# A change to a kernel

A Trainium2 kernel in Tile for eight cores. Each change is traced through the code before it is run; then its result is given, and at the end why.

## The inputs

From the reference program:

~~~python
D_MODEL = 1024
BATCH = 1
SEQ = 512
DEPTH = 2
GRID_W = 64
CTX_LEN = 256
N_MIXERS = 4
NORM_EPS = 1e-6
ROPE_THETA = 10000.0
HEAD_DIM = 64
BLOCK = 128
NEG_INF = -1e30
DIFF_HEADS = D_MODEL // (2 * HEAD_DIM)
DIFF_V_DIM = 2 * HEAD_DIM
DIFF_QK_WIDTH = 2 * DIFF_HEADS * HEAD_DIM
DIFF_V_WIDTH = DIFF_HEADS * DIFF_V_DIM
SHORT_CONV_W = 3
WIN_Q_HEADS = D_MODEL // HEAD_DIM
WIN_KV_HEADS = 4
WIN_GROUP = WIN_Q_HEADS // WIN_KV_HEADS
WINDOW = 128
SPAN = BLOCK + 2 * WINDOW
CONF_CONV_W = 31
D_FF = -(-(8 * D_MODEL) // (3 * 256)) * 256
kernel_name = "hybrid_interleaved_diffusion_block"
_drawn_inputs = setup_float32
def setup_float32(seed: int = 0) -> dict:
    key = jax.random.key(0)
    keys = iter(jax.random.split(key, 48))
    def nrm(shape, std):
        return jax.random.normal(next(keys), shape, jnp.float32) * std
    def gain(shape):
        return 1.0 + nrm(shape, 0.05)
    d = D_MODEL
    n_a, n_b, n_c, n_d = (_n_layers_of(k) for k in range(N_MIXERS))
    return {
        "x": nrm((BATCH, SEQ, d), 1.0),
        "c": nrm((BATCH, d), 1.0),
        "ctx": nrm((BATCH, CTX_LEN, d), 1.0),
        "c_ctx": nrm((d,), 1.0),
        "ada_w": nrm((DEPTH, d, 6 * d), 0.5 * d ** -0.5),
        "ada_b": nrm((DEPTH, 6 * d), 0.02),
        "norm1": gain((DEPTH, d)),
        "norm2": gain((DEPTH, d)),
        "ffn_w_gate_up": nrm((DEPTH, d, 2 * D_FF), d ** -0.5),
        "ffn_w_down": nrm((DEPTH, D_FF, d), D_FF ** -0.5),
        "diff_w_qkv": nrm((n_a, d, 2 * DIFF_QK_WIDTH + DIFF_V_WIDTH), d ** -0.5),
        "diff_w_o": nrm((n_a, DIFF_V_WIDTH, d), DIFF_V_WIDTH ** -0.5),
        "diff_q_norm": gain((n_a, HEAD_DIM)),
        "diff_k_norm": gain((n_a, HEAD_DIM)),
        "diff_lam_q1": nrm((n_a, HEAD_DIM), 0.1),
        "diff_lam_k1": nrm((n_a, HEAD_DIM), 0.1),
        "diff_lam_q2": nrm((n_a, HEAD_DIM), 0.1),
        "diff_lam_k2": nrm((n_a, HEAD_DIM), 0.1),
        "diff_subln": gain((n_a, DIFF_V_DIM)),
        "sc_w_in": nrm((n_b, d, 3 * d), d ** -0.5),
        "sc_conv_w": nrm((n_b, SHORT_CONV_W, d), SHORT_CONV_W ** -0.5),
        "sc_w_out": nrm((n_b, d, d), d ** -0.5),
        "win_w_qkv": nrm((n_c, d, (WIN_Q_HEADS + 2 * WIN_KV_HEADS) * HEAD_DIM), d ** -0.5),
        "win_w_o": nrm((n_c, d, d), d ** -0.5),
        "win_q_norm": gain((n_c, HEAD_DIM)),
        "win_k_norm": gain((n_c, HEAD_DIM)),
        "win_sink": nrm((n_c, WIN_Q_HEADS), 0.5),
        "cf_w_pw1": nrm((n_d, d, 2 * d), d ** -0.5),
        "cf_b_pw1": nrm((n_d, 2 * d), 0.01),
        "cf_dw_w": nrm((n_d, CONF_CONV_W, d), CONF_CONV_W ** -0.5),
        "cf_dw_b": nrm((n_d, d), 0.01),
        "cf_ln_g": gain((n_d, d)),
        "cf_ln_b": nrm((n_d, d), 0.01),
        "cf_w_pw2": nrm((n_d, d, d), d ** -0.5),
        "cf_b_pw2": nrm((n_d, d), 0.01),
    }
def setup_float32(seed=0):
    import zlib
    import numpy as np
    out = dict(_drawn_inputs(seed))
    spreads = {}
    factors = {'diff_q_norm': 8.0,
     'diff_k_norm': 8.0,
     'diff_lam_q1': 200.0,
     'diff_lam_k1': 3.383,
     'diff_lam_q2': 3.51,
     'diff_subln': 4.124,
     'norm2': 3.703}
    for name, (base, spread) in spreads.items():
        noise = np.random.default_rng([zlib.crc32(name.encode()), seed]).standard_normal(out[name].shape)
        drawn = base * np.exp(spread * noise) if base else spread * noise
        out[name] = jnp.asarray(drawn.astype(out[name].dtype))
    for name, factor in factors.items():
        out[name] = (out[name] * factor).astype(out[name].dtype)
    return out
def setup_inputs():
    return {k: jnp.asarray(v).astype(jnp.bfloat16) for k, v in setup_float32(0).items()}
~~~

## The kernel

This version passes the check below. Parts that the changes do not touch are left out, as marked.

~~~python
from contextlib import ExitStack
import math
import numpy as np
import ml_dtypes
import concourse.bass as bass
from concourse import mybir
BF = mybir.dt.bfloat16
F32 = mybir.dt.float32
HF = mybir.dt.float16
ACT = mybir.ActivationFunctionType
ALU = mybir.AluOpType
AX = mybir.AxisListType
ENG = mybir.EngineType
NOSYNC = mybir.DependencyInfo(mybir.DependencyClass.NoSync, mybir.DependencyReason.DATA)
SYNC = mybir.DependencyInfo(mybir.DependencyClass.Sync, mybir.DependencyReason.DATA)
P = 128
NC = 8
GROUPS = [list(range(NC))]
EPS = 1e-6
LAM_INIT = 0.2
TAB_LE = "natural_log_exp_and_others"
TAB_SILU = "silu_and_others"
def input_shard_spec():
    return {"ffn_w_down": (None, ("core_a", "core_b", "hbm"), None)}
def _const_tables():
# ... lines 26 to 40 left out
    return m.astype(ml_dtypes.bfloat16), cs
def kernel(tc, ins, outs):
    with tc.manual_schedule(engines={ENG.PE, ENG.Activation, ENG.DVE}):
        _body(tc, ins, outs)
def _body(tc, ins, outs):
# ... lines 46 to 52 left out
    pg = es.enter_context(tc.psum_pool(name="pg", bufs=2))
    sp_cm = tc.sbuf_pool(name="sp", bufs=1)
    pools = [sp_cm.__enter__()]
    def T(shape, dt, name):
        return pools[0].tile(shape, dt, name=name, tag=name)
    def K(shape, dt, name):
        return sb.tile(shape, dt, name=name)
    def after(inst, prev, kind=NOSYNC):
        tc.add_manual_dep(inst.ins, prev.ins.name, kind, reason="order")
    gates = {}
    def gate(name, inst):
        for l in gates.get(name, ()):
            after(l, inst, SYNC)
    queue = []
    def ld(dst, src, win=None, lim=3):
        l = nc.sync.dma_start(out=dst, in_=src)
        if queue:
            after(l, queue[-1])
        if len(queue) >= lim:
            after(l, queue[-lim], SYNC)
        queue.append(l)
        if win:
            gates.setdefault(win, []).append(l)
        return l
    def kp(src):
        return src.rearrange("(k p) c -> p k c", p=P)
    nc.scalar.preload_act_table_set(TAB_LE)
    xa = T([P, 6, 1024], BF, "xa")
# ... lines 81 to 87 left out
    wqkv = T([P, 8, 384], BF, "wqkv")
    W = ins["diff_w_qkv"][0]
    xsrc = ins["x"][0].rearrange("(a p) c -> p a c", p=P)
# ... lines 91 to 94 left out
    pid = nc.sync.partition_id()
# ... lines 96 to 104 left out
    nc.gpsimd.dma_start(out=vb[17:18].rearrange("o (a c) -> o a c", a=2), in_=ins["diff_q_norm"][0:1, :].unsqueeze(1).broadcast_to([1, 2, 64]))
    nc.gpsimd.dma_start(out=vb[18:19].rearrange("o (a c) -> o a c", a=2), in_=ins["diff_k_norm"][0:1, :].unsqueeze(1).broadcast_to([1, 2, 64]))
    for j, n in enumerate(("diff_lam_q1", "diff_lam_q2", "diff_lam_k1", "diff_lam_k2")):
        nc.gpsimd.dma_start(out=vb[19 + j // 2:20 + j // 2, 64 * (j % 2):64 * (j % 2) + 64], in_=ins[n][0:1, :])
    for i in range(4):
        ld(xa[:, i:i + 1, :], xsrc[:, i:i + 1, :], lim=99 if i < 3 else 2)
    def qk_cols(j):
        for m in range(2):
            c0 = j * 128 + 64 * m
            ld(wqkv[:, :, c0:c0 + 64], kp(W[:, bass.ds(pid * 64 + (j * 1024 + m * 512), 64)]))
    qk_cols(1)
    ld(xa[:, 4:6, :], csrc)
# ... lines 117 to 125 left out
    wo = K([P, 8, 1024], BF, "wo")
    for h in range(8):
        ld(wo[:, h:h + 1, :], kp(ins["diff_w_o"][0][h * P:(h + 1) * P, :]))
    wgu, wd = [], []
    def load_gu(l, win=None):
        g = wgu[l]
        for j in range(4):
            for q in range(2):
                ld(g[:, 2 * j:2 * j + 2, q * 352:(q + 1) * 352],
                   kp(ins["ffn_w_gate_up"][l][256 * j:256 * j + 256, bass.ds(pid * 352 + q * 2816, 352)]), win)
    def load_d(l, win=None):
        for j in range(3):
            w = 96 if j == 2 else 128
            ld(wd[l][0:w, j, :], ins["ffn_w_down"][l][j * P:j * P + w, :], win)
# ... lines 140 to 144 left out
    for h in range(4):
        ld(ada1b[:, 2 * h:2 * h + 2, :], kp(ins["ada_w"][1][256 * h:256 * h + 256, bass.ds(pid * 768, 768)]))
    load_d(0)
    win = K([P, 8, 384], BF, "win")
    for j in range(3):
        for q in range(2):
            ld(win[:, 4 * q:4 * q + 4, j * 128:(j + 1) * 128], kp(ins["sc_w_in"][0][512 * q:512 * q + 512, bass.ds(pid * 128 + j * 1024, 128)]), "A")
    wout = K([P, 8, 1024], BF, "wout")
    for h in range(8):
        ld(wout[:, h:h + 1, :], kp(ins["sc_w_out"][0][h * P:(h + 1) * P, :]), "A")
    load_gu(1, "A")
    load_d(1, "B")
    ident, perm, bones, ones = (cm[:, j, :] for j in range(4))
    epst = K([P, 2], F32, "epst")
# ... lines 159 to 162 left out
    def warm(n, w=512, pw=None):
        if pw is None:
            pw = pg.tile([P, 512], F32, name="pw", tag="bk")
        for _ in range(n):
            nc.tensor.matmul(pw[:, 0:w], lhsT=zz[:, 0:P], rhs=zz[:, 0:w], start=True, stop=True)
    def gather(dst, src, pat="R p f -> S p R f"):
        with tc.collective(replica_groups=GROUPS, shared_outs=[dst], sems=1) as cc:
            (s,) = cc.sems
            inc = cc.remote_dma_broadcast_einops(dst, src, remote_sem=s, repeat=pat)
            cc.wait_inc(s, inc, acquire=[dst])
            return cc.last_trigger
    with tc.psum_pool(name="pa", bufs=6) as pa:
        def bank(name, dt=F32, shape=None, pool=None):
            return (pool or pa).tile(shape or [P, 512], dt, name=name, tag="bk")
        warm(5)
        cs = T([P, 2, 8, 64], F32, "cs")
        exps = []
# ... lines 180 to 194 left out
        nc.vector.tensor_tensor(out=cT[:].rearrange("p a k -> p (a k)"), in0=pvc[:, 0:16], in1=e16[:], op=ALU.mult)
        for dst, src in exps[0:2]:
            nc.vector.tensor_copy(dst, src)
        mA_s = T([P, 6], F32, "mA_s")
        ss = T([P, 2], F32, "ss")
        junk = T([P, 2, 1024], BF, "junk")
        nc.scalar.activation(junk[:, 0, :], own[:, 0, :], ACT.Square, accum_out=ss[:, 0:1])
        nc.vector.scalar_tensor_tensor(out=junk[:, 1, :], in0=own[:, 1, :], scalar=1.0, in1=own[:, 1, :],
                                       op0=ALU.mult, op1=ALU.mult, accum_out=ss[:, 1:2])
# ... lines 204 to 217 left out
        vaT = K([P, 112], F32, "vaT")
        nc.vector.tensor_copy(vaT[:], pv[:, 0:112])
        n1T, abT = vaT[:, 0:16], vaT[:, 16:112]
        for dst, src in exps[2:4]:
            nc.vector.tensor_copy(dst, src)
        pv2 = bank("pv2", BF, [P, 1021])
        nc.tensor.transpose(pv2[:, 0:21], vb[:], ident[0:21, 0:21])
        vbT = K([P, 21], F32, "vbT")
        nc.vector.tensor_copy(vbT[:], pv2[:, 0:21])
        vcT = K([P, 3], F32, "vcT")
        n2T = vbT[:, 0:16]
        subT, qnT, knT, cwT = vbT[:, 16:17], vbT[:, 17:18], vbT[:, 18:19], vcT[:]
# ... lines 230 to 241 left out
        S1 = T([P, 4, 2, 2], F32, "S1")
        def ab(src):
            return src.rearrange("p (r j) -> p r j", j=2).unsqueeze(3).broadcast_to([P, 4, 2, 2])
        nc.vector.tensor_tensor(out=S1[:], in0=mAv[:, 4:8], in1=ab(abT[:, 8:16]), op=ALU.add)
        nc.vector.scalar_tensor_tensor(out=S1[:], in0=S1[:], scalar=1.0, in1=ab(n1T[:, 0:8]), op0=ALU.add, op1=ALU.mult)
        nc.vector.tensor_tensor(out=sh1[:], in0=mAv[:, 0:4], in1=ab(abT[:, 0:8]), op=ALU.add)
        aT = T([P, 8, 512], HF, "aT")
        acT = T([P, 8, 256], HF, "acT")
        def modulate(k, dst, c, src):
            S, sh = S1[:, k // 2, k % 2, c:c + 1], sh1[:, k // 2, k % 2, c:c + 1]
            if k % 2 == 0:
                nc.scalar.activation(dst, src, ACT.Identity, bias=sh, scale=S)
            else:
                nc.vector.tensor_scalar(out=dst, in0=src, scalar1=S, scalar2=sh, op0=ALU.mult, op1=ALU.add)
        def flip(k):
            px = bank("px")
            for i in range(4):
                nc.tensor.matmul(px[:, i * P:(i + 1) * P], lhsT=xt[i][:, k * P:(k + 1) * P], rhs=dg[:, i, :], start=True, stop=True)
            modulate(k, aT[:, k, :], 0, px[:])
        def flipc(k):
            px = bank("px")
            for kk in range(2):
                for i in range(2):
                    o = (2 * kk + i) * P
                    nc.tensor.matmul(px[:, o:o + P], lhsT=xt[4 + i][:, (k + kk) * P:(k + kk + 1) * P], rhs=dg[:, 4 + i, :], start=True, stop=True)
            for kk in range(2):
                modulate(k + kk, acT[:, k + kk, :], 1, px[:, 256 * kk:256 * kk + 256])
        kT = T([P, 768], HF, "kT")
        qT = T([P, 512], HF, "qT")
        def head_norm1(pq, n, gain, nm):
            sq = T([P, n], BF, "sq" + nm)
            nc.scalar.activation(sq[:], pq[:, 0:n], ACT.Square)
            if nm == "c":
                return sq, None, None
            u = T([P, n], HF, "u" + nm)
            v = T([P, n], HF, "v" + nm)
            nc.vector.scalar_tensor_tensor(out=u[:], in0=pq[:, 0:n], scalar=gain, in1=cos, op0=ALU.mult, op1=ALU.mult)
            nc.vector.scalar_tensor_tensor(out=v[:], in0=pq[:, 0:n], scalar=gain, in1=sin, op0=ALU.mult, op1=ALU.mult)
            return sq, u, v
        def head_sum(n, nm, suv):
            pss = bank("pss" + nm)
            nc.tensor.matmul(pss[:, 0:n], lhsT=bones, rhs=suv[0][:], start=True, stop=True)
            return pss
        def head_r(n, nm, pss, bias):
            r = T([P, n], F32, "r" + nm)
            nc.scalar.activation(r[:], pss[:, 0:n], ACT.Ln, bias=epst[:, 0:1], scale=1.0 / 64)
            nc.scalar.activation(r[:], r[:], ACT.Exp, scale=-0.5, bias=bias)
            return r
        def head_rope(n, nm, suv):
            pr = bank("pr" + nm)
            nc.tensor.matmul(pr[:, 0:n], lhsT=ident, rhs=suv[1][:], start=True, stop=False)
            nc.tensor.matmul(pr[:, 0:n], lhsT=perm, rhs=suv[2][:], start=False, stop=True)
            return pr
        vv = T([P, 6, P], BF, "vv")
        def vproj(pvv, i, src, o):
            for k in range(8):
                nc.tensor.matmul(pvv[:, (i - o) * P:(i - o + 1) * P], lhsT=src[:, k, (i - o) * P:(i - o + 1) * P],
                                 rhs=wqkv[:, k, 256:384], start=(k == 0), stop=(k == 7))
        def kstep(pq, c0, k, src=None, n=512):
            nc.tensor.matmul(pq[:, 0:n], lhsT=wqkv[:, k, c0:c0 + 128], rhs=(src or aT)[:, k, :], start=(k == 0), stop=(k == 7))
        for k in range(6):
            flip(k)
# ... lines 304 to 308 left out
        hk = head_norm1(pqk, 512, knT, "k")
        for k in range(0, 8, 2):
            flipc(k)
        pssk = head_sum(512, "k", hk)
        prk = head_rope(512, "k", hk)
        pqq = bank("pqq", pool=pg)
        for k in range(8):
            kstep(pqq, 0, k)
        rk = head_r(512, "k", pssk, 0.0)
        nc.vector.tensor_tensor(out=kT[:, 0:512], in0=prk[:], in1=rk[:], op=ALU.mult)
        hq = head_norm1(pqq, 512, qnT, "q")
        pqc = bank("pqc", pool=pg)
        for k in range(8):
            kstep(pqc, 128, k, acT, 256)
        hc = head_norm1(pqc, 256, knT, "c")
        pssq = head_sum(512, "q", hq)
        pssc = head_sum(256, "c", hc)
        rq = head_r(512, "q", pssq, epst[:, 1:2])
        lam = K([P, 8], F32, "lam")
        lq = T([P, 2], F32, "lq")
        onef = T([P, P], F32, "onef")
# ... lines 330 to 338 left out
        def lam_ops():
            nc.vector.scalar_tensor_tensor(out=nlam, in0=lam[:, 1:2], scalar=-LAM_INIT, in1=lam[:, 0:1], op0=ALU.add, op1=ALU.subtract)
            nc.vector.scalar_tensor_tensor(out=lam[:, 3:4], in0=nlam, scalar=-1.0, in1=nlam, op0=ALU.mult, op1=ALU.max)
            nc.vector.tensor_scalar(out=lam[:, 3:4], in0=lam[:, 3:4], scalar1=1.0, scalar2=None, op0=ALU.max)
            nc.vector.reciprocal(Li, lam[:, 3:4])
            nc.vector.tensor_tensor(out=nlL, in0=nlam, in1=Li, op=ALU.mult)
            nc.vector.scalar_tensor_tensor(out=epsL, in0=Li, scalar=EPS, in1=Li, op0=ALU.mult, op1=ALU.mult)
            nc.vector.tensor_scalar(out=g08[:], in0=subT, scalar1=1.0 - LAM_INIT, scalar2=None, op0=ALU.mult)
        nc.scalar.activation(lam[:, 0:2], pl[:, 0:2], ACT.Exp)
        pvv = bank("pvv")
        vproj(pvv, 0, aT, 0)
        vproj(pvv, 1, aT, 0)
        prq = head_rope(512, "q", hq)
        nc.vector.tensor_tensor(out=qT[:], in0=prq[:], in1=rq[:], op=ALU.mult)
        rc = head_r(256, "c", pssc, 0.0)
        nc.vector.scalar_tensor_tensor(out=kT[:, 512:768], in0=pqc[:, 0:256], scalar=knT, in1=rc[:], op0=ALU.mult, op1=ALU.mult)
        vproj(pvv, 2, aT, 0)
        vproj(pvv, 3, aT, 0)
        nc.scalar.copy(vv[:, 0:4, :].rearrange("p a c -> p (a c)"), pvv[:])
        pvw = bank("pvw")
        vproj(pvw, 4, acT, 4)
        vproj(pvw, 5, acT, 4)
        nc.scalar.copy(vv[:, 4:6, :].rearrange("p a c -> p (a c)"), pvw[:, 0:256])
        lam_ops()
    oTn = K([P, 512], BF, "oTn")
    oall = K([P, 8, 64], BF, "oall")
    mB1 = K([P, 8, 6], F32, "mB1")
    nag0 = [K([P, 8, 2, 64], BF, f"nag0{q}") for q in range(4)]
    nag0r = K([P, 8, 64], F32, "nag0r")
    mod0 = K([P, 4, 8], F32, "mod0")
    S2a = K([P, 8], F32, "S2a")
    sh2a = K([P, 8], HF, "sh2a")
    h0 = K([P, 8, 64], F32, "h0")
# ... lines 372 to 374 left out
    mB_s = T([P, 4], F32, "mB_s")
    mB = K([P, 8, 4], F32, "mB")
    ro = T([P, 512], F32, "ro")
    osq = T([P, 512], BF, "osq")
    with tc.psum_pool(name="pb", bufs=2, reuse_waits="tile") as pb, tc.psum_pool(name="pb1", bufs=1, reuse_waits="tile") as pb1:
        st = {}
        def scores(i, m):
            if m == 0:
                st[i] = dict(sm=T([P, 8], F32, f"sm{i}"), dd=T([P, 2, P], BF, f"dd{i}"), e=[])
            sm = st[i]["sm"]
            S = pb.tile([P, 1024], F32, name="S", tag="S")
            for lo, hi in ((0, 512), (512, 768)):
                nc.tensor.matmul(S[:, lo:hi], lhsT=qT[64 * m:64 * m + 64, i * P:(i + 1) * P], rhs=kT[64 * m:64 * m + 64, lo:hi],
                                 start=True, stop=True)
            nc.vector.tensor_reduce(out=sm[:, m:m + 1], in_=S[:, 0:768], axis=AX.X, op=ALU.max, negate=True)
            e = T([P, 768], BF, f"e{i % 2}_{m}")
            nc.scalar.activation(e[:], S[:, 0:768], ACT.Exp, bias=sm[:, m:m + 1], scale=1.0, accum_out=sm[:, 2 + m:3 + m])
            st[i]["e"].append(e)
        def weights(i):
            sm = st[i]["sm"]
            nc.vector.reciprocal(sm[:, 4:6], sm[:, 2:4])
            for mm in range(2):
                (nc.gpsimd if mm and i < 3 else nc.vector).tensor_scalar(out=st[i]["dd"][:, mm, :], in0=ident, scalar1=sm[:, 4 + mm:5 + mm],
                                        scalar2=(Li if mm == 0 else nlL), op0=ALU.mult, op1=ALU.mult)
        def combine(i):
            pt = pb1.tile([P, 1024], F32, name="pt", tag="pt")
            for kt in range(6):
                for m in range(2):
                    nc.tensor.matmul(pt[:, kt * P:(kt + 1) * P], lhsT=st[i]["e"][m][:, kt * P:(kt + 1) * P], rhs=st[i]["dd"][:, m, :],
                                     start=(m == 0), stop=(m == 1))
            st[i]["pt"] = pt
            st[i]["at"] = T([P, 6, P], BF, f"at{i % 2}")
        def evac_a(i):
            nc.scalar.copy(st[i]["at"][:, 0:4, :].rearrange("p k q -> p (k q)"), st[i]["pt"][:, 0:512])
        def evac_v(i):
            nc.vector.tensor_copy(st[i]["at"][:, 4:6, :].rearrange("p k q -> p (k q)"), st[i]["pt"][:, 512:768])
        def fill(n, w=480):
            warm(n, w, st["pm2"][:, 512 - w:512])
        def values(i):
            if i == 0:
                st["po0"] = pg.tile([P, 512], F32, name="po", tag="bk")
            if i == 2:
                st["po1"] = pb.tile([P, 1024], F32, name="po1", tag="S")
                st["pos"] = pb.tile([P, 1024], F32, name="pos", tag="S")
            po = st["po0"][:, i * P:(i + 1) * P] if i < 2 else st["po1"][:, (i - 2) * 512:(i - 2) * 512 + P]
            for kt in range(6):
                nc.tensor.matmul(po, lhsT=vv[:, kt, :], rhs=st[i]["at"][:, kt, :], start=(kt == 0), stop=(kt == 5))
        def opart(lo, hi):
            if lo == 0:
                return st["po0"][:, 0:256], st["pos"][:, 0:256]
            i = lo // P - 2
            return st["po1"][:, 512 * i:512 * i + P], (st["pos"][:, 512:640] if i == 0 else st["pos"][:, 256:384])
        def onorm1(lo, hi):
            po, pos = opart(lo, hi)
            nc.scalar.activation(osq[:, lo:hi], po, ACT.Square)
            nc.tensor.matmul(pos, lhsT=ones, rhs=osq[:, lo:hi], start=True, stop=True)
        def onorm2(lo, hi):
            po, pos = opart(lo, hi)
            nc.scalar.activation(ro[:, lo:hi], pos, ACT.Ln, bias=epsL, scale=1.0 / 128)
            nc.scalar.activation(ro[:, lo:hi], ro[:, lo:hi], ACT.Exp, scale=-0.5)
            nc.vector.scalar_tensor_tensor(out=oTn[:, lo:hi], in0=po, scalar=g08[:, 0:1], in1=ro[:, lo:hi], op0=ALU.mult, op1=ALU.mult)
        def modpart(c):
            for j in range(2 * c, 2 * c + 2):
                for k in range(8):
                    nc.tensor.matmul(st["pm2"][:, j:j + 1], lhsT=ada1a[:, k, j * 128:(j + 1) * 128], rhs=cT[:, 0, k:k + 1],
                                     start=(k == 0), stop=(k == 7))
        st["pm2"] = pg.tile([P, 512], F32, name="pm2", tag="bk")
        scores(0, 0)
        scores(0, 1)
        pxo = pb1.tile([P, 1024], BF, name="pxo", tag="pt")
        for k in range(8):
            nc.tensor.transpose(pxo[:, k * 64:(k + 1) * 64], xo[:, k * P:(k + 1) * P], ident[0:64, 0:64])
        nc.tensor.transpose(pxo[:, 512:515], vc[:], ident[0:3, 0:3])
        nc.scalar.copy(h0[:].rearrange("p k t -> p (k t)"), pxo[:, 0:512])
        nc.scalar.copy(vcT[:], pxo[:, 512:515])
        fill(4)
        for i in range(1, 4):
            scores(i, 0)
            weights(i - 1)
            if i > 1:
                evac_v(i - 2)
            if i == 1:
                fill(2)
            if i > 1:
                values(i - 2)
            scores(i, 1)
            if i == 1:
                modpart(0)
            if i == 2:
                modpart(1)
                nc.scalar.copy(mB_s[:], st["pm2"][:, 0:4])
                gather(mB[:], mB_s[:])
            combine(i - 1)
            evac_a(i - 1)
        weights(3)
        evac_v(2)
        values(2)
        onorm1(0, 256)
        combine(3)
        onorm2(0, 256)
        onorm1(256, 384)
        evac_a(3)
        evac_v(3)
        onorm2(256, 384)
        for j in range(3):
            nc.gpsimd.tensor_scalar(out=dw[:, j, :], in0=ident, scalar1=vcT[:, j:j + 1], scalar2=1.0, op0=ALU.mult, op1=ALU.mult)
        values(3)
        onorm1(384, 512)
        onorm2(384, 512)
        nc.vector.tensor_tensor(out=mod0[:].rearrange("p b c -> p (b c)"), in0=mB[:].rearrange("p r j -> p (r j)"), in1=abT[:, 16:48], op=ALU.add)
        nc.vector.scalar_tensor_tensor(out=S2a[:], in0=mod0[:, 2, :], scalar=1.0, in1=n2T[:, 0:8], op0=ALU.add, op1=ALU.mult)
        nc.vector.tensor_copy(sh2a[:], mod0[:, 1, :])
    sp_cm.__exit__(None, None, None)
    pools[0] = es.enter_context(tc.sbuf_pool(name="sl", bufs=1, reuse_waits="tile"))
    pf = es.enter_context(tc.psum_pool(name="pf", bufs=6, reuse_waits="tile"))
    def fb(name, dt=F32, shape=None):
        return pf.tile(shape or [P, 512], dt, name=name, tag="bk")
    PAIRS = [(0, 2), (2, 4), (4, 6), (6, 8)]
    AG = "R p f -> S p R f"
    def send(dst, src, sem, a2a=False):
        kw = dict(rearrange="R p S f -> S p R f") if a2a else dict(repeat=AG)
        return box[0].remote_dma_broadcast_einops(dst, src, remote_sem=sem, **kw)
    def flat(t):
        return t[:].rearrange("p r f t -> p r (f t)")
    class Spread:
        def __init__(self, nm, h, S, dst, rdst, sems):
            self.h, self.S, self.dst, self.rdst, self.sems = h, S, dst, rdst, sems
            self.sq = T([P, 8, 64], BF, "nsq")
            self.a = [T([P, 2, 64], BF, f"na{q}") for q in range(4)]
            self.r = T([P, 64], F32, "nr")
            self.n = 0
            self.incs = []
        def piece(self, q):
            lo, hi = PAIRS[q]
            nc.vector.tensor_tensor(out=self.a[q][:], in0=self.h[:, lo:hi, :], in1=self.S[:, lo:hi].unsqueeze(2).broadcast_to([P, 2, 64]), op=ALU.mult)
            nc.scalar.activation(self.sq[:, lo:hi, :], self.h[:, lo:hi, :], ACT.Square)
            self.incs.append(send(flat(self.dst[q]), self.a[q][:].rearrange("p f t -> p (f t)"), self.sems[q]))
        def add(self, q):
            if q == 0:
                self.pss = pg.tile([P, 512], F32, name="nss", tag="bk")
            for k in PAIRS[q]:
                pass
            for k in range(*PAIRS[q]):
                nc.tensor.matmul(self.pss[:, 0:64], lhsT=ones, rhs=self.sq[:, k, :], start=(self.n == 0), stop=(self.n == 7))
                self.n += 1
        def close(self):
            nc.scalar.activation(self.r[:], self.pss[:, 0:64], ACT.Ln, bias=epst[:, 0:1], scale=1.0 / 1024)
            nc.scalar.activation(self.r[:], self.r[:], ACT.Exp, scale=-0.5)
            inc = send(self.rdst[:], self.r[:], self.sems[4])
            self.trigger = box[0].last_trigger
            for q in range(4):
                box[0].wait_inc(self.sems[q], self.incs[q], acquire=[flat(self.dst[q])])
            box[0].wait_inc(self.sems[4], inc, acquire=[self.rdst[:]])
            self.rall = self.rdst[:].rearrange("p r t -> p (r t)")
    def out_proj(w, act_in, hin, gate_, hn, sp_):
        for q in range(4):
            py = fb("py", shape=[P, 2, 64])
            for j, f in enumerate(range(*PAIRS[q])):
                for k in range(8):
                    nc.tensor.matmul(py[:, j, :], lhsT=w[:, k, f * P:(f + 1) * P], rhs=act_in[:, k, :], start=(k == 0), stop=(k == 7))
            for j, f in enumerate(range(*PAIRS[q])):
                nc.vector.scalar_tensor_tensor(out=hn[:, f, :], in0=py[:, j, :], scalar=gate_[:, f:f + 1],
                                               in1=hin[:, f, :], op0=ALU.mult, op1=ALU.add)
            sp_.piece(q)
            if q:
                sp_.add(q - 1)
    COLS = [(0, 128), (128, 256), (256, 352)]
    def col_bias(w, tiles, sh, nm):
        pb_ = pg.tile([P, 512], F32, name="pbias", tag="bk")
        for j, (c0, c1) in enumerate(tiles):
            for k in range(8):
                nc.tensor.matmul(pb_[0:c1 - c0, j:j + 1], lhsT=w[:, k, c0:c1], rhs=sh[:, k:k + 1], start=(k == 0), stop=(k == 7))
        b = T([P, 8], F32, "bias" + nm)
        for j, (c0, c1) in enumerate(tiles):
            if c1 - c0 == P and j + 1 < len(tiles) and tiles[j + 1][1] - tiles[j + 1][0] == P and j % 3 == 0:
                n = 3 if j + 2 < len(tiles) and tiles[j + 2][1] - tiles[j + 2][0] == P else 2
                nc.vector.tensor_copy(b[:, j:j + n], pb_[:, j:j + n])
            elif c1 - c0 < P:
                nc.vector.tensor_copy(b[0:c1 - c0, j:j + 1], pb_[0:c1 - c0, j:j + 1])
        return b
    GU = [(352 * h + c0, 352 * h + c1) for h in range(2) for c0, c1 in COLS]
    def ffn(l, sp_, bias, g2, rcv, rsems, fin, mid):
        pgs = [fb(f"pgu{j}") for j in range(6)]
        act = []
        nc.scalar.preload_act_table_set(TAB_SILU)
        def mmu(j, ks):
            c0, c1 = GU[j]
            for k in ks:
                nc.tensor.matmul(pgs[j][0:c1 - c0, :], lhsT=wgu[l][:, k, c0:c1], rhs=sp_.dst[k // 2][:, :, k % 2, :],
                                 start=(k == 0), stop=(k == 7))
        for q in range(2):
            for j in (0, 3, 1, 4, 2, 5):
                mmu(j, range(*PAIRS[q]))
        for j in (0, 3, 1, 4, 2, 5):
            mmu(j, range(4, 8))
        rall = sp_.rall
        for j in range(3):
            w = COLS[j][1] - COLS[j][0]
# ... lines 573 to 585 left out
        def mm(pd, ft, j):
            a, w = act[j]
            nc.tensor.matmul(pd[:], lhsT=wd[l][0:w, j, ft * P:(ft + 1) * P], rhs=a[0:w], start=(j == 0), stop=(j == 2))
        def evac(pd, ft):
            dst = snd[ft // 2][:, :, ft % 2, :]
            src = pd[:].rearrange("p (s t) -> p s t", s=8)
            if ft % 2 == 1:
                nc.scalar.activation(dst, src, ACT.Copy, scale=g2[:, ft:ft + 1])
            else:
                nc.vector.tensor_scalar(out=dst, in0=src, scalar1=g2[:, ft:ft + 1], scalar2=None, op0=ALU.mult)
        def summed(q):
            pr = fb("prs", shape=[P, 2, 64])
            for r in range(8):
                nc.tensor.matmul(pr[:], lhsT=ident, rhs=rcv[q][:, r, :, :], start=(r == 0), stop=(r == 7))
            return pr
        pds = [pg.tile([P, 512], F32, name="pd", tag="bk") for _ in range(2)] + [fb("pd") for _ in range(2)]
# ... lines 602 to 604 left out
        incs = []
        for ft in range(8):
# ... lines 607 to 614 left out
            if ft % 2:
                q = ft // 2
                incs.append(send(flat(rcv[q]), snd[q][:].rearrange("p s f t -> p s (f t)"), rsems[q], True))
                box[0].wait_inc(rsems[q], incs[q], acquire=[flat(rcv[q])])
            if ft == 6:
                fin(0, summed(0))
        for q in range(1, 4):
            fin(q, summed(q))
    box = [None]
    def fresh(pool, nm):
        return ([pool([P, 8, 2, 64], BF, f"{nm}{q}") for q in range(4)], pool([P, 8, 64], F32, f"{nm}r"))
    mod1 = K([P, 6, 8], F32, "mod1")
# ... lines 627 to 629 left out
    h1 = K([P, 8, 64], F32, "h1")
    with tc.collective(replica_groups=GROUPS, shared_outs=[oall[:], mB1[:], nag0r[:]] + [flat(t) for t in nag0], sems=7) as cc:
        box[0] = cc
        inc = send(oall[:], oTn[:].rearrange("p (s t) -> p s t", s=8), cc.sems[0], True)
        cc.wait_inc(cc.sems[0], inc, acquire=[oall[:]])
        b0 = col_bias(wgu[0], GU, sh2a, "0")
        sp0 = Spread("0", h1, S2a, nag0, nag0r, cc.sems[1:6])
        out_proj(wo, oall, h0, mod0[:, 0, :], h1, sp0)
        pm3 = fb("pm3")
        for j in range(6):
            for k in range(8):
                nc.tensor.matmul(pm3[:, j:j + 1], lhsT=ada1b[:, k, j * 128:(j + 1) * 128], rhs=cTk[:, k:k + 1],
                                 start=(k == 0), stop=(k == 7))
        sp0.add(3)
        sp0.close()
        gate("A", sp0.trigger)
        mB1_s = T([P, 6], F32, "mB1_s")
        nc.vector.tensor_copy(mB1_s[:], pm3[:, 0:6])
        inc = send(mB1[:], mB1_s[:], cc.sems[6])
        cc.wait_inc(cc.sems[6], inc, acquire=[mB1[:]])
    nc.vector.tensor_tensor(out=mod1[:].rearrange("p b c -> p (b c)"), in0=mB1[:].rearrange("p r j -> p (r j)"), in1=abT[:, 48:96], op=ALU.add)
    nc.vector.scalar_tensor_tensor(out=S1b[:], in0=mod1[:, 1, :], scalar=1.0, in1=n1T[:, 8:16], op0=ALU.add, op1=ALU.mult)
    nc.vector.scalar_tensor_tensor(out=S2b[:], in0=mod1[:, 4, :], scalar=1.0, in1=n2T[:, 8:16], op0=ALU.add, op1=ALU.mult)
    for j, src in enumerate((0, 3)):
        nc.vector.tensor_copy(shb[:, j, :], mod1[:, src, :])
    rcv0 = [T([P, 8, 2, 64], BF, f"rcv0{q}") for q in range(4)]
    rcv1 = [T([P, 8, 2, 64], BF, f"rcv1{q}") for q in range(4)]
# ... lines 657 to 663 left out
    with tc.collective(replica_groups=GROUPS, shared_outs=outs_, sems=23) as cc:
        box[0] = cc
        sm_ = cc.sems
        sp1 = Spread("1", h2, S1b, nag1, nag1r, sm_[4:9])
        bcv = []
        def mid0():
            bcv.append(col_bias(win, [(0, 128), (128, 256), (256, 384)], shb[:, 0, :], "c"))
        def fin0(q, pr):
            lo, hi = PAIRS[q]
            nc.vector.tensor_tensor(out=h2[:, lo:hi, :], in0=pr[:], in1=h1[:, lo:hi, :], op=ALU.add)
            sp1.piece(q)
            if q:
                sp1.add(q - 1)
        ffn(0, sp0, b0, mod0[:, 3, :], rcv0, sm_[0:4], fin0, mid0)
        pcv = [fb(f"pcv{j}") for j in range(3)]
        bcv = bcv[0]
        def mmc(j, ks):
            for k in ks:
                nc.tensor.matmul(pcv[j][:], lhsT=win[:, k, j * P:(j + 1) * P], rhs=nag1[k // 2][:, :, k % 2, :], start=(k == 0), stop=(k == 7))
        sp1.add(3)
        sp1.close()
        gate("B", sp1.trigger)
        for q in range(2):
            for j in (1, 2, 0):
                mmc(j, range(*PAIRS[q]))
        for j in (1, 2, 0):
            mmc(j, range(4, 8))
        rall = sp1.rall
        tcv = T([P, 512], F32, "tcv")
        nc.vector.tensor_tensor(out=tcv[:], in0=pcv[1][:], in1=rall, op=ALU.mult)
        csb = T([P, 512], F32, "csb")
        nc.scalar.activation(csb[:], tcv[:], ACT.Identity, bias=bcv[:, 1:2])
# ... lines 696 to 710 left out
        inc = send(gall[:], gg[:].rearrange("p (s t) -> p s t", s=8), sm_[9], True)
        cc.wait_inc(sm_[9], inc, acquire=[gall[:]])
        b1 = col_bias(wgu[1], GU, shb[:, 1, :], "1")
        sp2 = Spread("2", h3, S2b, nag2, nag2r, sm_[10:15])
# ... lines 715 to 720 left out
        oinc = []
        def out_piece(q):
            pot = fb("pot", BF, [P, 1024])
            for k in range(*PAIRS[q]):
                nc.tensor.transpose(pot[0:64, (k % 2) * P:(k % 2 + 1) * P], hb[:, k, :], ident)
            (nc.vector.tensor_copy if q % 2 else nc.scalar.copy)(obs[q][:], pot[0:64, 0:256])
            oinc.append(send(oas[q][:], obs[q][:], sm_[19 + q]))
        def fin1(q, pr):
            lo, hi = PAIRS[q]
            nc.vector.tensor_tensor(out=hb[:, lo:hi, :], in0=pr[:], in1=h3[:, lo:hi, :], op=ALU.add)
            if q:
                out_piece(q - 1)
        ffn(1, sp2, b1, mod1[:, 5, :], rcv1, sm_[15:19], fin1, lambda: None)
        out_piece(3)
        for q in range(4):
            cc.wait_inc(sm_[19 + q], oinc[q], acquire=[oas[q][:]])
    for q in range(4):
        nc.sync.dma_start(out=out[0, :, q * 256:(q + 1) * 256].rearrange("(r t) c -> t r c", r=8), in_=oas[q][:])
    es.close()
~~~

## The check

Each version is built for the chip and then run in the instruction-level simulator with its race detector on. The run must end, and the outputs must be finite and agree with the reference within bounds. A version can fail by a data race, a semaphore race, a deadlock, NaN or inf, wrong values, a read of memory that it has not written, or a refusal by the build. The simulator fills memory that was never written with NaN and refuses most reads of bytes that still belong to an earlier tile. Tile gives a tile its slot at its first write; tiles of one tag take their slots in the order in which the code first writes them, while other ready work may be reordered; a deadlock over slots is found when the kernel is built.

## Change 1, to the kernel above

~~~diff
--- before.py
+++ after.py
@@ -107,7 +107,7 @@
     for j, n in enumerate(("diff_lam_q1", "diff_lam_q2", "diff_lam_k1", "diff_lam_k2")):
         nc.gpsimd.dma_start(out=vb[19 + j // 2:20 + j // 2, 64 * (j % 2):64 * (j % 2) + 64], in_=ins[n][0:1, :])
     for i in range(4):
-        ld(xa[:, i:i + 1, :], xsrc[:, i:i + 1, :], lim=99 if i < 3 else 2)
+        ld(xa[:, i:i + 1, :], xsrc[:, i:i + 1, :], lim=99)
     def qk_cols(j):
         for m in range(2):
             c0 = j * 128 + 64 * m
@@ -146,9 +146,10 @@
         ld(ada1b[:, 2 * h:2 * h + 2, :], kp(ins["ada_w"][1][256 * h:256 * h + 256, bass.ds(pid * 768, 768)]))
     load_d(0)
     win = K([P, 8, 384], BF, "win")
-    for j in range(3):
-        for q in range(2):
-            ld(win[:, 4 * q:4 * q + 4, j * 128:(j + 1) * 128], kp(ins["sc_w_in"][0][512 * q:512 * q + 512, bass.ds(pid * 128 + j * 1024, 128)]), "A")
+    for q in range(2):
+        for j in range(3):
+            ld(win[:, 4 * q:4 * q + 4, j * 128:(j + 1) * 128], kp(ins["sc_w_in"][0][512 * q:512 * q + 512, bass.ds(pid * 128 + j * 1024, 128)]),
+               "O" if q == 0 else "A")
     wout = K([P, 8, 1024], BF, "wout")
     for h in range(8):
         ld(wout[:, h:h + 1, :], kp(ins["sc_w_out"][0][h * P:(h + 1) * P, :]), "A")
@@ -195,6 +196,8 @@
         nc.vector.tensor_tensor(out=cT[:].rearrange("p a k -> p (a k)"), in0=pvc[:, 0:16], in1=e16[:], op=ALU.mult)
         for dst, src in exps[0:2]:
             nc.vector.tensor_copy(dst, src)
+        for dst, src in exps[2:4]:
+            nc.gpsimd.tensor_copy(dst, src)
         mA_s = T([P, 6], F32, "mA_s")
         ss = T([P, 2], F32, "ss")
         junk = T([P, 2, 1024], BF, "junk")
@@ -218,8 +221,6 @@
         vaT = K([P, 112], F32, "vaT")
         nc.vector.tensor_copy(vaT[:], pv[:, 0:112])
         n1T, abT = vaT[:, 0:16], vaT[:, 16:112]
-        for dst, src in exps[2:4]:
-            nc.vector.tensor_copy(dst, src)
         pv2 = bank("pv2", BF, [P, 1021])
         nc.tensor.transpose(pv2[:, 0:21], vb[:], ident[0:21, 0:21])
         vbT = K([P, 21], F32, "vbT")
@@ -292,11 +293,6 @@
             nc.tensor.matmul(pr[:, 0:n], lhsT=ident, rhs=suv[1][:], start=True, stop=False)
             nc.tensor.matmul(pr[:, 0:n], lhsT=perm, rhs=suv[2][:], start=False, stop=True)
             return pr
-        vv = T([P, 6, P], BF, "vv")
-        def vproj(pvv, i, src, o):
-            for k in range(8):
-                nc.tensor.matmul(pvv[:, (i - o) * P:(i - o + 1) * P], lhsT=src[:, k, (i - o) * P:(i - o + 1) * P],
-                                 rhs=wqkv[:, k, 256:384], start=(k == 0), stop=(k == 7))
         def kstep(pq, c0, k, src=None, n=512):
             nc.tensor.matmul(pq[:, 0:n], lhsT=wqkv[:, k, c0:c0 + 128], rhs=(src or aT)[:, k, :], start=(k == 0), stop=(k == 7))
         for k in range(6):
@@ -310,20 +306,24 @@
         for k in range(0, 8, 2):
             flipc(k)
         pssk = head_sum(512, "k", hk)
-        prk = head_rope(512, "k", hk)
         pqq = bank("pqq", pool=pg)
         for k in range(8):
             kstep(pqq, 0, k)
         rk = head_r(512, "k", pssk, 0.0)
+        hq = head_norm1(pqq, 512, qnT, "q")
+        prk = head_rope(512, "k", hk)
         nc.vector.tensor_tensor(out=kT[:, 0:512], in0=prk[:], in1=rk[:], op=ALU.mult)
-        hq = head_norm1(pqq, 512, qnT, "q")
         pqc = bank("pqc", pool=pg)
         for k in range(8):
             kstep(pqc, 128, k, acT, 256)
+        pssq = head_sum(512, "q", hq)
+        rq = head_r(512, "q", pssq, epst[:, 1:2])
         hc = head_norm1(pqc, 256, knT, "c")
-        pssq = head_sum(512, "q", hq)
+        prq = head_rope(512, "q", hq)
+        nc.vector.tensor_tensor(out=qT[:], in0=prq[:], in1=rq[:], op=ALU.mult)
         pssc = head_sum(256, "c", hc)
-        rq = head_r(512, "q", pssq, epst[:, 1:2])
+        rc = head_r(256, "c", pssc, 0.0)
+        nc.vector.scalar_tensor_tensor(out=kT[:, 512:768], in0=pqc[:, 0:256], scalar=knT, in1=rc[:], op0=ALU.mult, op1=ALU.mult)
         lam = K([P, 8], F32, "lam")
         lq = T([P, 2], F32, "lq")
         onef = T([P, P], F32, "onef")
@@ -345,20 +345,6 @@
             nc.vector.scalar_tensor_tensor(out=epsL, in0=Li, scalar=EPS, in1=Li, op0=ALU.mult, op1=ALU.mult)
             nc.vector.tensor_scalar(out=g08[:], in0=subT, scalar1=1.0 - LAM_INIT, scalar2=None, op0=ALU.mult)
         nc.scalar.activation(lam[:, 0:2], pl[:, 0:2], ACT.Exp)
-        pvv = bank("pvv")
-        vproj(pvv, 0, aT, 0)
-        vproj(pvv, 1, aT, 0)
-        prq = head_rope(512, "q", hq)
-        nc.vector.tensor_tensor(out=qT[:], in0=prq[:], in1=rq[:], op=ALU.mult)
-        rc = head_r(256, "c", pssc, 0.0)
-        nc.vector.scalar_tensor_tensor(out=kT[:, 512:768], in0=pqc[:, 0:256], scalar=knT, in1=rc[:], op0=ALU.mult, op1=ALU.mult)
-        vproj(pvv, 2, aT, 0)
-        vproj(pvv, 3, aT, 0)
-        nc.scalar.copy(vv[:, 0:4, :].rearrange("p a c -> p (a c)"), pvv[:])
-        pvw = bank("pvw")
-        vproj(pvw, 4, acT, 4)
-        vproj(pvw, 5, acT, 4)
-        nc.scalar.copy(vv[:, 4:6, :].rearrange("p a c -> p (a c)"), pvw[:, 0:256])
         lam_ops()
     oTn = K([P, 512], BF, "oTn")
     oall = K([P, 8, 64], BF, "oall")
@@ -378,18 +364,25 @@
     osq = T([P, 512], BF, "osq")
     with tc.psum_pool(name="pb", bufs=2, reuse_waits="tile") as pb, tc.psum_pool(name="pb1", bufs=1, reuse_waits="tile") as pb1:
         st = {}
-        def scores(i, m):
+        def s_mm(i, m):
             if m == 0:
-                st[i] = dict(sm=T([P, 8], F32, f"sm{i}"), dd=T([P, 2, P], BF, f"dd{i}"), e=[])
-            sm = st[i]["sm"]
+                st[i] = dict(sm=T([P, 8], F32, f"sm{i}"), dd=T([P, 2, P], BF, f"dd{i}"), e=[], S=[])
             S = pb.tile([P, 1024], F32, name="S", tag="S")
+            st[i]["S"].append(S)
             for lo, hi in ((0, 512), (512, 768)):
                 nc.tensor.matmul(S[:, lo:hi], lhsT=qT[64 * m:64 * m + 64, i * P:(i + 1) * P], rhs=kT[64 * m:64 * m + 64, lo:hi],
                                  start=True, stop=True)
-            nc.vector.tensor_reduce(out=sm[:, m:m + 1], in_=S[:, 0:768], axis=AX.X, op=ALU.max, negate=True)
+        def s_max(i, m):
+            nc.vector.tensor_reduce(out=st[i]["sm"][:, m:m + 1], in_=st[i]["S"][m][:, 0:768], axis=AX.X, op=ALU.max, negate=True)
+        def s_exp(i, m):
+            sm = st[i]["sm"]
             e = T([P, 768], BF, f"e{i % 2}_{m}")
-            nc.scalar.activation(e[:], S[:, 0:768], ACT.Exp, bias=sm[:, m:m + 1], scale=1.0, accum_out=sm[:, 2 + m:3 + m])
+            nc.scalar.activation(e[:], st[i]["S"][m][:, 0:768], ACT.Exp, bias=sm[:, m:m + 1], scale=1.0, accum_out=sm[:, 2 + m:3 + m])
             st[i]["e"].append(e)
+        def scores(i, m):
+            s_mm(i, m)
+            s_max(i, m)
+            s_exp(i, m)
         def weights(i):
             sm = st[i]["sm"]
             nc.vector.reciprocal(sm[:, 4:6], sm[:, 2:4])
@@ -434,56 +427,78 @@
             nc.scalar.activation(ro[:, lo:hi], ro[:, lo:hi], ACT.Exp, scale=-0.5)
             nc.vector.scalar_tensor_tensor(out=oTn[:, lo:hi], in0=po, scalar=g08[:, 0:1], in1=ro[:, lo:hi], op0=ALU.mult, op1=ALU.mult)
         def modpart(c):
-            for j in range(2 * c, 2 * c + 2):
+            for j in range(4):
                 for k in range(8):
                     nc.tensor.matmul(st["pm2"][:, j:j + 1], lhsT=ada1a[:, k, j * 128:(j + 1) * 128], rhs=cT[:, 0, k:k + 1],
                                      start=(k == 0), stop=(k == 7))
         st["pm2"] = pg.tile([P, 512], F32, name="pm2", tag="bk")
+        vv = T([P, 6, P], BF, "vv")
         scores(0, 0)
         scores(0, 1)
-        pxo = pb1.tile([P, 1024], BF, name="pxo", tag="pt")
+        pvv = pb1.tile([P, 1024], F32, name="pvv", tag="pt")
+        def vproj(lo, hi):
+            for i in range(lo, hi):
+                src, o = (aT, 0) if i < 4 else (acT, 4)
+                for k in range(8):
+                    nc.tensor.matmul(pvv[:, i * P:(i + 1) * P], lhsT=src[:, k, (i - o) * P:(i - o + 1) * P],
+                                     rhs=wqkv[:, k, 256:384], start=(k == 0), stop=(k == 7))
+        vproj(0, 3)
+        scores(1, 0)
+        weights(0)
+        vproj(3, 6)
+        s_mm(1, 1)
+        s_max(1, 1)
+        nc.scalar.copy(vv[:, 0:4, :].rearrange("p a c -> p (a c)"), pvv[:, 0:512])
+        nc.vector.tensor_copy(vv[:, 4:6, :].rearrange("p a c -> p (a c)"), pvv[:, 512:768])
+        s_exp(1, 1)
+        s_mm(2, 0)
+        s_max(2, 0)
+        combine(0)
+        evac_a(0)
+        s_exp(2, 0)
+        weights(1)
+        evac_v(0)
+        s_mm(2, 1)
+        s_max(2, 1)
+        s_exp(2, 1)
+        modpart(0)
+        values(0)
+        combine(1)
+        evac_a(1)
+        scores(3, 0)
+        weights(2)
+        evac_v(1)
+        nc.vector.tensor_copy(mB_s[:], st["pm2"][:, 0:4])
+        gather(mB[:], mB_s[:])
+        scores(3, 1)
+        values(1)
+        combine(2)
+        evac_a(2)
+        weights(3)
+        evac_v(2)
+        nc.vector.tensor_tensor(out=mod0[:].rearrange("p b c -> p (b c)"), in0=mB[:].rearrange("p r j -> p (r j)"), in1=abT[:, 16:48], op=ALU.add)
+        nc.vector.scalar_tensor_tensor(out=S2a[:], in0=mod0[:, 2, :], scalar=1.0, in1=n2T[:, 0:8], op0=ALU.add, op1=ALU.mult)
+        nc.vector.tensor_copy(sh2a[:], mod0[:, 1, :])
+        fill(3)
+        combine(3)
+        values(2)
+        onorm1(0, 256)
+        onorm2(0, 256)
+        evac_a(3)
+        evac_v(3)
+        onorm1(256, 384)
+        onorm2(256, 384)
+        values(3)
+        onorm1(384, 512)
+        onorm2(384, 512)
+        pxo = pg.tile([P, 1024], BF, name="pxo", tag="bk")
         for k in range(8):
             nc.tensor.transpose(pxo[:, k * 64:(k + 1) * 64], xo[:, k * P:(k + 1) * P], ident[0:64, 0:64])
         nc.tensor.transpose(pxo[:, 512:515], vc[:], ident[0:3, 0:3])
-        nc.scalar.copy(h0[:].rearrange("p k t -> p (k t)"), pxo[:, 0:512])
-        nc.scalar.copy(vcT[:], pxo[:, 512:515])
-        fill(4)
-        for i in range(1, 4):
-            scores(i, 0)
-            weights(i - 1)
-            if i > 1:
-                evac_v(i - 2)
-            if i == 1:
-                fill(2)
-            if i > 1:
-                values(i - 2)
-            scores(i, 1)
-            if i == 1:
-                modpart(0)
-            if i == 2:
-                modpart(1)
-                nc.scalar.copy(mB_s[:], st["pm2"][:, 0:4])
-                gather(mB[:], mB_s[:])
-            combine(i - 1)
-            evac_a(i - 1)
-        weights(3)
-        evac_v(2)
-        values(2)
-        onorm1(0, 256)
-        combine(3)
-        onorm2(0, 256)
-        onorm1(256, 384)
-        evac_a(3)
-        evac_v(3)
-        onorm2(256, 384)
+        nc.vector.tensor_copy(h0[:].rearrange("p k t -> p (k t)"), pxo[:, 0:512])
+        nc.vector.tensor_copy(vcT[:], pxo[:, 512:515])
         for j in range(3):
             nc.gpsimd.tensor_scalar(out=dw[:, j, :], in0=ident, scalar1=vcT[:, j:j + 1], scalar2=1.0, op0=ALU.mult, op1=ALU.mult)
-        values(3)
-        onorm1(384, 512)
-        onorm2(384, 512)
-        nc.vector.tensor_tensor(out=mod0[:].rearrange("p b c -> p (b c)"), in0=mB[:].rearrange("p r j -> p (r j)"), in1=abT[:, 16:48], op=ALU.add)
-        nc.vector.scalar_tensor_tensor(out=S2a[:], in0=mod0[:, 2, :], scalar=1.0, in1=n2T[:, 0:8], op0=ALU.add, op1=ALU.mult)
-        nc.vector.tensor_copy(sh2a[:], mod0[:, 1, :])
     sp_cm.__exit__(None, None, None)
     pools[0] = es.enter_context(tc.sbuf_pool(name="sl", bufs=1, reuse_waits="tile"))
     pf = es.enter_context(tc.psum_pool(name="pf", bufs=6, reuse_waits="tile"))
@@ -503,17 +518,15 @@
             self.a = [T([P, 2, 64], BF, f"na{q}") for q in range(4)]
             self.r = T([P, 64], F32, "nr")
             self.n = 0
-            self.incs = []
         def piece(self, q):
             lo, hi = PAIRS[q]
             nc.vector.tensor_tensor(out=self.a[q][:], in0=self.h[:, lo:hi, :], in1=self.S[:, lo:hi].unsqueeze(2).broadcast_to([P, 2, 64]), op=ALU.mult)
             nc.scalar.activation(self.sq[:, lo:hi, :], self.h[:, lo:hi, :], ACT.Square)
-            self.incs.append(send(flat(self.dst[q]), self.a[q][:].rearrange("p f t -> p (f t)"), self.sems[q]))
+            inc = send(flat(self.dst[q]), self.a[q][:].rearrange("p f t -> p (f t)"), self.sems[q])
+            box[0].wait_inc(self.sems[q], inc, acquire=[flat(self.dst[q])])
         def add(self, q):
             if q == 0:
                 self.pss = pg.tile([P, 512], F32, name="nss", tag="bk")
-            for k in PAIRS[q]:
-                pass
             for k in range(*PAIRS[q]):
                 nc.tensor.matmul(self.pss[:, 0:64], lhsT=ones, rhs=self.sq[:, k, :], start=(self.n == 0), stop=(self.n == 7))
                 self.n += 1
@@ -522,8 +535,6 @@
             nc.scalar.activation(self.r[:], self.r[:], ACT.Exp, scale=-0.5)
             inc = send(self.rdst[:], self.r[:], self.sems[4])
             self.trigger = box[0].last_trigger
-            for q in range(4):
-                box[0].wait_inc(self.sems[q], self.incs[q], acquire=[flat(self.dst[q])])
             box[0].wait_inc(self.sems[4], inc, acquire=[self.rdst[:]])
             self.rall = self.rdst[:].rearrange("p r t -> p (r t)")
     def out_proj(w, act_in, hin, gate_, hn, sp_):
@@ -553,7 +564,7 @@
                 nc.vector.tensor_copy(b[0:c1 - c0, j:j + 1], pb_[0:c1 - c0, j:j + 1])
         return b
     GU = [(352 * h + c0, 352 * h + c1) for h in range(2) for c0, c1 in COLS]
-    def ffn(l, sp_, bias, g2, rcv, rsems, fin, mid):
+    def ffn(l, sp_, bias, g2, rcv, rsems, fin, mid, between):
         pgs = [fb(f"pgu{j}") for j in range(6)]
         act = []
         nc.scalar.preload_act_table_set(TAB_SILU)
@@ -562,11 +573,10 @@
             for k in ks:
                 nc.tensor.matmul(pgs[j][0:c1 - c0, :], lhsT=wgu[l][:, k, c0:c1], rhs=sp_.dst[k // 2][:, :, k % 2, :],
                                  start=(k == 0), stop=(k == 7))
-        for q in range(2):
-            for j in (0, 3, 1, 4, 2, 5):
-                mmu(j, range(*PAIRS[q]))
         for j in (0, 3, 1, 4, 2, 5):
-            mmu(j, range(4, 8))
+            mmu(j, range(0, 2))
+        for j in (0, 3, 1, 4, 2, 5):
+            mmu(j, range(2, 8))
         rall = sp_.rall
         for j in range(3):
             w = COLS[j][1] - COLS[j][0]
@@ -619,6 +629,7 @@
             if ft == 6:
                 fin(0, summed(0))
         for q in range(1, 4):
+            between(q)
             fin(q, summed(q))
     box = [None]
     def fresh(pool, nm):
@@ -632,21 +643,23 @@
         box[0] = cc
         inc = send(oall[:], oTn[:].rearrange("p (s t) -> p s t", s=8), cc.sems[0], True)
         cc.wait_inc(cc.sems[0], inc, acquire=[oall[:]])
-        b0 = col_bias(wgu[0], GU, sh2a, "0")
-        sp0 = Spread("0", h1, S2a, nag0, nag0r, cc.sems[1:6])
-        out_proj(wo, oall, h0, mod0[:, 0, :], h1, sp0)
+        gate("O", cc.last_trigger)
         pm3 = fb("pm3")
         for j in range(6):
             for k in range(8):
                 nc.tensor.matmul(pm3[:, j:j + 1], lhsT=ada1b[:, k, j * 128:(j + 1) * 128], rhs=cTk[:, k:k + 1],
                                  start=(k == 0), stop=(k == 7))
-        sp0.add(3)
-        sp0.close()
-        gate("A", sp0.trigger)
         mB1_s = T([P, 6], F32, "mB1_s")
         nc.vector.tensor_copy(mB1_s[:], pm3[:, 0:6])
         inc = send(mB1[:], mB1_s[:], cc.sems[6])
         cc.wait_inc(cc.sems[6], inc, acquire=[mB1[:]])
+        warm(5)
+        sp0 = Spread("0", h1, S2a, nag0, nag0r, cc.sems[1:6])
+        out_proj(wo, oall, h0, mod0[:, 0, :], h1, sp0)
+        b0 = col_bias(wgu[0], GU, sh2a, "0")
+        sp0.add(3)
+        sp0.close()
+        gate("A", sp0.trigger)
     nc.vector.tensor_tensor(out=mod1[:].rearrange("p b c -> p (b c)"), in0=mB1[:].rearrange("p r j -> p (r j)"), in1=abT[:, 48:96], op=ALU.add)
     nc.vector.scalar_tensor_tensor(out=S1b[:], in0=mod1[:, 1, :], scalar=1.0, in1=n1T[:, 8:16], op0=ALU.add, op1=ALU.mult)
     nc.vector.scalar_tensor_tensor(out=S2b[:], in0=mod1[:, 4, :], scalar=1.0, in1=n2T[:, 8:16], op0=ALU.add, op1=ALU.mult)
@@ -674,20 +687,24 @@
             sp1.piece(q)
             if q:
                 sp1.add(q - 1)
-        ffn(0, sp0, b0, mod0[:, 3, :], rcv0, sm_[0:4], fin0, mid0)
-        pcv = [fb(f"pcv{j}") for j in range(3)]
-        bcv = bcv[0]
+        pcv = []
         def mmc(j, ks):
             for k in ks:
                 nc.tensor.matmul(pcv[j][:], lhsT=win[:, k, j * P:(j + 1) * P], rhs=nag1[k // 2][:, :, k % 2, :], start=(k == 0), stop=(k == 7))
+        def between0(q):
+            if q == 3:
+                pcv.extend(fb(f"pcv{j}") for j in range(3))
+                for j in (1, 2, 0):
+                    mmc(j, range(0, 2))
+        ffn(0, sp0, b0, mod0[:, 3, :], rcv0, sm_[0:4], fin0, mid0, between0)
+        bcv = bcv[0]
+        mmc(1, range(2, 4))
         sp1.add(3)
         sp1.close()
         gate("B", sp1.trigger)
-        for q in range(2):
-            for j in (1, 2, 0):
-                mmc(j, range(*PAIRS[q]))
-        for j in (1, 2, 0):
-            mmc(j, range(4, 8))
+        mmc(1, range(4, 8))
+        mmc(2, range(2, 8))
+        mmc(0, range(2, 8))
         rall = sp1.rall
         tcv = T([P, 512], F32, "tcv")
         nc.vector.tensor_tensor(out=tcv[:], in0=pcv[1][:], in1=rall, op=ALU.mult)
@@ -729,9 +746,11 @@
             lo, hi = PAIRS[q]
             nc.vector.tensor_tensor(out=hb[:, lo:hi, :], in0=pr[:], in1=h3[:, lo:hi, :], op=ALU.add)
             if q:
-                out_piece(q - 1)
-        ffn(1, sp2, b1, mod1[:, 5, :], rcv1, sm_[15:19], fin1, lambda: None)
-        out_piece(3)
+                out_piece(q)
+        def between1(q):
+            if q == 1:
+                out_piece(0)
+        ffn(1, sp2, b1, mod1[:, 5, :], rcv1, sm_[15:19], fin1, lambda: None, between1)
         for q in range(4):
             cc.wait_inc(sm_[19 + q], oinc[q], acquire=[oas[q][:]])
     for q in range(4):
~~~

### Trace

1. Hunks in order.
 - The `x` load `i == 3` gets `lim=99`.
 - The `win` loads become q-outer. Half q=0 goes to gate "O", half q=1 to "A".
 - `exps[2:4]` move earlier and onto GpSimd.
 - `vv` and `vproj` leave the `pa` phase. The k, q and c head steps are reordered.
 - `scores` splits into `s_mm`, `s_max`, `s_exp`.
 - `modpart` covers four columns. The attention sequence is unrolled: `pvv` in tag "pt", `pxo` in `pg`.
 - `Spread.piece` waits at once.
 - `ffn` gains `between`, and its k split becomes 0:2 then 2:8.
 - The first collective puts `pm3` first, adds `warm(5)` and moves `col_bias`.
 - `pcv` is started inside `ffn(0)`. `out_piece` is re-timed.

2. Loads. `lim=99` drops only the SYNC edge for the fourth x load; the NOSYNC chain through `queue[-1]` remains. Each x load writes its own `xa[:, i:i+1, :]`, so no bytes overlap. For `win`, (q, j) still covers 2×3 blocks of `[4, 128]`, all of `[8, 384]`. Is gate "O" reached without the gated loads? It is `cc.last_trigger` after the `oall` send, which needs `oTn`, which reads no `win`. Gate "A" is `sp0.trigger`, later. The weights `wo`, `ada1b` and the layer-0 FFN weights that `load_d(0)` ends stand earlier in the chain. No circle.

3. `nc.gpsimd.tensor_copy(dst, src)`. GpSimd cannot touch PSUM, as the Trainium skill's PSUM page says, so the operands matter. The lines that fill `exps` (180 to 194) are left out. By name the copies belong to `cs`, an SBUF tile; no printed line puts a PSUM operand there. This stays unseen. Readers of `cos` and `sin` in `head_norm1` come later and are ordered by the tracked tile write.

4. Head steps. PE now runs `pssk`, `pqq`, `prk`, `pqc`, `pssq`, `prq`, `pssc`. Each `bank` not given `pg` draws from six `pa` slots, and no more than a few are open together. ACT runs the `rk` Ln/Exp, then the q Square; DVE runs q's u and v, then `kT[:, 0:512] = prk*rk`. Does `prq` precede u/v? `hq` is written before it. `pqc` in `pg` takes a slot whose earlier readers stand before it on ACT and DVE. `kT[:, 512:768]` reads `pqc` and `rc`, both done earlier in code. `qT` and all of `kT` are complete before `scores(0, 0)`.

5. Tag "S", two slots of two banks. First writes: S00, S01, S10, S11, S20, S21, S30, S31, po1, pos. S20 takes S10's slot, whose last reader is the exp in `scores(1, 0)`, before `s_mm(2, 0)`. S21 takes S11's; `s_exp(1, 1)`, on ACT, stands before `s_mm(2, 1)`. S30 follows `s_exp(2, 0)`. po1 (`values(2)`) follows `scores(3, 0)`, and pos (`onorm1(0, 256)`) follows `scores(3, 1)`. No slot waits on a later instruction.

6. Tag "pt", one slot of two banks: pvv, pt0, pt1, pt2, pt3.
 - pvv: 6×128 = 768 F32 columns. i=0..3 lie in bank 0, i=4,5 in bank 1, and no matmul straddles. Each eight-matmul group ends before the next `start`, and clearing bits leaves finished data. `aT` serves i<4 and `acT[:, k, 0:256]` serves 4 and 5.
 - The release of pvv is the ACT copy of columns 0:512 and the DVE copy of 512:768, both before `combine(0)`.
 - pt1 needs `evac_a(0)` and `evac_v(0)`, both ahead of `combine(1)`; pt2 needs `evac_v(1)`; pt3 needs `evac_v(2)`. All stand earlier.

7. The one-buffer tiles. `e0_0` is rewritten by `s_exp(2, 0)`, placed after `combine(0)`, which reads the old one. Could ACT and PE hold each other? `combine(0)` needs `weights(0)` (DVE and GpSimd, after `lam_ops`) and the two pvv copies; ACT reaches its copy before `s_exp(1, 1)`. PE is not held by `s_exp(2, 0)`. `weights(1)` on DVE needs `s_exp(1, 1)`, ahead of `evac_a(0)` on ACT. `e1_0` in `scores(3, 0)` follows `combine(1)`. `at0` is rewritten by `evac_a(2)` after `values(0)`, `at1` by `evac_a(3)` after `values(1)`. Closed with margin.

8. `pg`, two slots; from pm2 up to `ffn(0)`: pm2 (first written by `modpart(0)`), po, pxo, pw, nss, pbias.
 - `modpart` ignores `c`, but runs j = 0..3 in one call, so `mB_s` gets all four columns.
 - `fill(3)` writes pm2 columns 32:512 after the DVE copy of 0:4 and after `modpart`; the tracked pair is ordered.
 - pxo takes pm2's or po's slot; both have had their last access earlier (`fill(3)`, `onorm2(0, 256)`). Its 1024 bf16 are 2 KiB, one bank.
 - pw, nss and pbias: nss stays open until `close`, while pbias takes the other slot after pw. Two slots suffice.

9. `mod0`, `S2a`, `sh2a` now run before `combine(3)`. DVE waits there for the `mB` gather. Every core's `mB_s` copy and send stand before that wait, so each core's contribution leaves first. `h0` and `vcT` are written by DVE from pxo before `out_proj` and the `dw` operations read them.

10. `warm(5)` inside the first collective runs after `sp_cm.__exit__`. It reads `zz`. Was `zz` in the closed pool? Its allocation falls in omitted lines 159 to 162, beside `epst = K(...)`. If it came from `T`, `warm(5)` would read a tile of a closed pool. The printed lines do not decide this.

11. Waits. `piece` sends on `sems[q]` and waits at once for the same `inc`, one semaphore per piece and one send each; the four waits removed from `close` are these. Would an early wait block a send that peers need? At ft=6 in `ffn(0)`, `fin0(0, …)` sends nag1[0] and waits. Each peer's nag1[0] needs only rcv[0], sent at ft=1. The ft=7 send follows even if the waiting queue is strictly in order. In `out_proj` the pieces 0..3 are symmetric over cores. `mB1` uses `sems[6]` alone.

12. Accumulation and `pf` slots. `mmu` runs k=0,1, then 2..7, with start at 0 and stop at 7, in six separate banks. `pcv[1]`: 0:2, 2:4, 4:8; `pcv[2]` and `pcv[0]`: 0:2, 2:8. First writes in `pf` in `ffn(0)`: six pgu, five pd, prs0, pd, prs1, prs2, pcv1, pcv2, pcv0, prs3. Before prs3, three pcv stay open and prs0 is free after the DVE add in `fin0(0)`, so a slot exists. PE waits for nag1[0] at `between0(3)`; peers' piece 0 does not depend on that.

13. Output. `fin1(0)` writes `hb[:, 0:2]`; `between1(1)` sends piece 0; `fin1(1..3)` send pieces 1..3 after their own adds. `oinc` holds four entries in order, matched by the four final waits. `bcv[0]` is bound after `ffn(0)` has run `mid0`.

14. Weighing. Nothing printed breaks an order, a slot count or an accumulation group. The two unseen dependencies, `zz`'s pool and the memory of the `exps` operands, carry the remaining risk. The riskiest visible access is `s_exp(2, 0)` over `e0_0`, closed by `combine(0)` standing before it. The forecast is a pass.

Verdict before the run: it passes the check (chance of passing: 77 in 100).

### Result

The version passed the check.

## Why change 1 passed

A near version failed with a data race:

~~~text
concourse.bass_interp.WorkerRaceCondition: Worker process crashed during simulation: 1 (exit code 1), 2 (exit code 1), 4 (exit code 1), 5 (exit code 1), 6 (exit code 1), 7 (exit code 1), 8 (exit code 1)
Worker 1 raised bass_rust.RaceCondition: Multi-core race on nag10_1040: prior op issued by core 0, current op issued by core 0 (detected on core 0)
READ(nag10_1040) without proper synchronization with prior op WRITE(nag10_1040) that updates collective_5_88 to 18, but this READ only waited on collective_5_88 >= 16.
[cut]
~~~

From that version to this one:

~~~diff
--- before.py
+++ after.py
@@ -519,15 +519,13 @@
             self.r = T([P, 64], F32, "nr")
             self.n = 0
-            self.incs = []
         def piece(self, q):
             lo, hi = PAIRS[q]
             nc.vector.tensor_tensor(out=self.a[q][:], in0=self.h[:, lo:hi, :], in1=self.S[:, lo:hi].unsqueeze(2).broadcast_to([P, 2, 64]), op=ALU.mult)
             nc.scalar.activation(self.sq[:, lo:hi, :], self.h[:, lo:hi, :], ACT.Square)
-            self.incs.append(send(flat(self.dst[q]), self.a[q][:].rearrange("p f t -> p (f t)"), self.sems[q]))
+            inc = send(flat(self.dst[q]), self.a[q][:].rearrange("p f t -> p (f t)"), self.sems[q])
+            box[0].wait_inc(self.sems[q], inc, acquire=[flat(self.dst[q])])
         def add(self, q):
             if q == 0:
                 self.pss = pg.tile([P, 512], F32, name="nss", tag="bk")
-            for k in PAIRS[q]:
-                pass
             for k in range(*PAIRS[q]):
                 nc.tensor.matmul(self.pss[:, 0:64], lhsT=ones, rhs=self.sq[:, k, :], start=(self.n == 0), stop=(self.n == 7))
@@ -538,6 +536,4 @@
             inc = send(self.rdst[:], self.r[:], self.sems[4])
             self.trigger = box[0].last_trigger
-            for q in range(4):
-                box[0].wait_inc(self.sems[q], self.incs[q], acquire=[flat(self.dst[q])])
             box[0].wait_inc(self.sems[4], inc, acquire=[self.rdst[:]])
             self.rall = self.rdst[:].rearrange("p r t -> p (r t)")
~~~

The riskiest move is the early read of `nag1`. `between0(3)` now runs `mmc(j, range(0, 2))` inside `ffn(0)`, and `mmc(1, range(2, 4))` follows it. Both come before `sp1.close()`. A `wait_inc` executes nothing by default: this core's later accesses to the `acquire=` buffers wait for the count. It must therefore stand ahead of the read in the code.

In this version `piece` holds `box[0].wait_inc(self.sems[q], inc, acquire=[flat(self.dst[q])])` directly after its send. `fin0(0)` to `fin0(2)` have run by `between0(3)`, so the waits for pieces 0 to 2 precede both early reads.

The near version declared the four waits in `close`, after those reads. Its message fits: a READ of `nag10_1040` waited only on `collective_5_88 >= 16`, while the WRITE raised it to 18. The message does not name the instruction. The read is likely a matmul of `mmc(j, range(0, 2))`. The 16 is likely a count left by earlier use of that semaphore, with 18 being the first sender's addition of 2.

In the kernel before change 1 every `mmc` ran after `sp1.close()`, so declaring the waits there was early enough. The deciding rule comes from the tools' settled behaviour and agrees with the message.

On a chip. No chip run of this version is shown, and a pass in the simulator leaves that open.

The trace in hindsight. The forecast was right. The decision belonged to steps 11 and 12, but they closed only part of the real risk. Steps 1 and 11 are false where they say `piece` "waits at once": by default `wait_inc` holds no engine and gates later accesses to `dst[q]`, so step 11's question about a blocked send had no basis. It noted that the four waits moved, but not that they must precede the early `mmc` reads. Step 12's "PE waits for nag1[0] at between0(3)" is true only because the wait moved into `piece`.

Step 3 rested on left-out lines (`exps`) and step 10 on left-out lines (`zz`); the pass settles both for the simulator. Step 14 called `s_exp(2, 0)` over `e0_0` the riskiest visible access, but the near version failed at the early read of `nag1[0]`. No second fault was named.

To carry over. When a change moves a read of a collective's destination earlier, check that the `wait_inc` naming that buffer in `acquire=` stands before the read in code order, since it gates only later accesses.
